# A change to a kernel

A Trainium2 kernel in Tile for eight cores. Each change is traced through the code before it is run; then its result is given, and at the end why.

## The inputs

From the reference program:

~~~python
D_MODEL = 1024
BATCH = 1
SEQ = 512
DEPTH = 2
HEAD_DIM = 64
NA_HEADS = 8
DIFF_HEADS = 4
GQA_Q_HEADS = 8
GQA_KV_HEADS = 2
BRANCH_WIDTH = 512
N_BRANCHES = 3
D_FF = 2816
GRID_W = 64
NA_WIN_ROWS = 8
NA_WIN_COLS = 16
WINDOW = 128
BLOCK = 128
T5_BUCKETS = 32
T5_MAX_DIST = 128
T5_HEADS = DIFF_HEADS + GQA_Q_HEADS
NEG_INF = -1e30
EPS = 1e-6
PROJ_SPLITS = (
    NA_HEADS * HEAD_DIM, NA_HEADS * HEAD_DIM, NA_HEADS * HEAD_DIM,
    DIFF_HEADS * 2 * HEAD_DIM, DIFF_HEADS * 2 * HEAD_DIM, DIFF_HEADS * 2 * HEAD_DIM,
    GQA_Q_HEADS * HEAD_DIM, GQA_KV_HEADS * HEAD_DIM, GQA_KV_HEADS * HEAD_DIM,
)
W_IN_COLS = sum(PROJ_SPLITS)
PROJ_OFFSETS = tuple(sum(PROJ_SPLITS[:i + 1]) for i in range(len(PROJ_SPLITS) - 1))
kernel_name = "hybrid_parallel_gated_encoder"
_drawn_inputs = setup_float32
def setup_float32(seed: int = 0) -> dict:
    key = jax.random.key(0)
    ks = jax.random.split(key, 16)
    def nrm(k, shape, scale):
        return jax.random.normal(k, shape, jnp.float32) * scale
    return {
        "x": nrm(ks[0], (BATCH, SEQ, D_MODEL), 1.0),
        "w_in": nrm(ks[1], (DEPTH, D_MODEL, W_IN_COLS), D_MODEL ** -0.5),
        "w_branch": nrm(ks[2], (DEPTH, N_BRANCHES, BRANCH_WIDTH, D_MODEL), BRANCH_WIDTH ** -0.5),
        "w_gate": nrm(ks[3], (DEPTH, D_MODEL, N_BRANCHES * D_MODEL), D_MODEL ** -0.5),
        "b_gate": nrm(ks[4], (DEPTH, N_BRANCHES * D_MODEL), 0.02),
        "w_o": nrm(ks[5], (DEPTH, D_MODEL, D_MODEL), D_MODEL ** -0.5),
        "norm_g": 1.0 + nrm(ks[6], (DEPTH, 3, D_MODEL), 0.02),
        "final_g": 1.0 + nrm(ks[7], (D_MODEL,), 0.02),
        "ffn_w_gate": nrm(ks[8], (DEPTH, 2, D_MODEL, D_FF), D_MODEL ** -0.5),
        "ffn_w_up": nrm(ks[9], (DEPTH, 2, D_MODEL, D_FF), D_MODEL ** -0.5),
        "ffn_w_down": nrm(ks[10], (DEPTH, 2, D_FF, D_MODEL), D_FF ** -0.5),
        "na_rpb": nrm(ks[11], (DEPTH, NA_HEADS, 2 * NA_WIN_ROWS - 1, 2 * NA_WIN_COLS - 1), 0.1),
        "diff_lambda": nrm(ks[12], (DEPTH, 4, HEAD_DIM), 0.1),
        "diff_subln_g": 1.0 + nrm(ks[13], (DEPTH, 2 * HEAD_DIM), 0.02),
        "gqa_sink": nrm(ks[14], (DEPTH, GQA_Q_HEADS), 0.5),
        "rel_bias_table": nrm(ks[15], (T5_BUCKETS, T5_HEADS), 0.1),
    }
def setup_float32(seed=0):
    import zlib
    import numpy as np
    out = dict(_drawn_inputs(seed))
    spreads = {}
    factors = {'b_gate': 8.0,
     'final_g': 2.855,
     'na_rpb': 6.242,
     'diff_lambda': 2.699,
     'diff_subln_g': 4.578,
     'gqa_sink': 8.0}
    for name, (base, spread) in spreads.items():
        noise = np.random.default_rng([zlib.crc32(name.encode()), seed]).standard_normal(out[name].shape)
        drawn = base * np.exp(spread * noise) if base else spread * noise
        out[name] = __import__('jax').numpy.asarray(drawn.astype(out[name].dtype))
    for name, factor in factors.items():
        out[name] = (out[name] * factor).astype(out[name].dtype)
    return out
def setup_inputs():
    return {k: jnp.asarray(v).astype(jnp.bfloat16) for k, v in setup_float32(0).items()}
~~~

## The kernel

This version passes the check below. Parts that the changes do not touch are left out, as marked.

~~~python
import math
import ml_dtypes
import numpy as np
from concourse import bass, mybir
BF = mybir.dt.bfloat16
F32 = mybir.dt.float32
ALU = mybir.AluOpType
ACT = mybir.ActivationFunctionType
GROUPS = [list(range(8))]
EPS = 1e-6
# ... lines 11 to 22 stand in the diff
        "ffn_w_down": (None, None, a, None),
        "w_branch": (None, None, None, a),
        "w_o": (None, None, a),
        "na_rpb": (None, a, None, None),
# ... lines 27 to 33 left out
def _consts():
    bf = ml_dtypes.bfloat16
    rel = np.arange(1024) - 511
    onehot = np.concatenate(
# ... lines 38 to 43 left out
    namask = np.concatenate([m64, m64], 0).astype(bf)
# ... lines 45 to 48 left out
def kernel(tc, ins, outs):
    nc = tc.nc
    v, sc, gp, te, sy = nc.vector, nc.scalar, nc.gpsimd, nc.tensor, nc.sync
    ident_np, onehot_np, namask_np, par_np = _consts()
    d_ident = nc.inline_tensor(ident_np, name="c_ident")
    d_onehot = nc.inline_tensor(onehot_np, name="c_onehot")
    d_namask = nc.inline_tensor(namask_np, name="c_namask")
# ... lines 56 to 62 stand in the diff
        tc.sbuf_pool(name="work", bufs=2) as sp,
        tc.psum_pool(name="ps", bufs=8) as pp,
        tc.manual_schedule(engines={ET.PE, ET.DVE, ET.Activation, ET.SP}),
    ):
        def psum(dtype=F32, n=512):
# ... lines 68 to 85 stand in the diff
                    mybir.DependencyInfo(mybir.DependencyClass.Sync, mybir.DependencyReason.DATA),
                    reason="bounded prefetch",
                )
            queue.append(i)
        wg, wu, wd = {}, {}, {}
        def load_ffn(l, i):
            g = wp.tile([128, 8, 352], BF, tag="wg", bufs=2, name=f"wg{l}{i}")
            u = wp.tile([128, 8, 352], BF, tag="wu", bufs=2, name=f"wu{l}{i}")
            d = wp.tile([128, 3, 1024], BF, tag="wd", bufs=2, name=f"wd{l}{i}")
            gs = ins["ffn_w_gate"][l, i].rearrange("(k p) m -> p k m", p=128)
            us = ins["ffn_w_up"][l, i].rearrange("(k p) m -> p k m", p=128)
# ... lines 97 to 111 stand in the diff
        v.memset(tabs[32:33, 0:1], 0.0)
        v.memset(tabs[32:33, 1:2], 1.0)
        sy.dma_start(out=tabs[0:32, 0:1], in_=ins["rel_bias_table"][:, bass.ds(pid // 2, 1)])
        sy.dma_start(out=tabs[0:32, 1:2], in_=ins["rel_bias_table"][:, bass.ds(pid + 4, 1)])
        lamw = kp.tile([128, 2, 4, 64], BF, name="lamw")
# ... lines 117 to 122 left out
        sy.dma_start(out=subg[:], in_=ins["diff_subln_g"][:, :].rearrange("l p -> p l"))
# ... lines 124 to 130 left out
        sy.dma_start(out=sinkr[:], in_=ins["gqa_sink"][:, :].rearrange("l o -> o l").broadcast_to([128, 2]))
        win, wgt, wac, wbb, wo = {}, {}, {}, {}, {}
        def load_attn(l, part):
            if part == 0:
                win[l] = wp.tile([128, 8, 768], BF, tag="win", name=f"win{l}")
            w, src = win[l], ins["w_in"][l]
# ... lines 137 to 154 left out
        def load_gate(l):
# ... lines 156 to 165 left out
        def load_out(l):
# ... lines 167 to 178 left out
        ones = kp.tile([128, 128], BF, name="ones")
        v.memset(ones[:], 1.0)
        inv = kp.tile([8, 1], BF, name="inv")
# ... lines 182 to 195 stand in the diff
            ) as cc:
                incs = []
                for sem, (d, s_, mode, pat) in zip(cc.sems, items):
# ... lines 199 to 225 stand in the diff
            row = sp.tile([1, HT], BF, tag=f"row{s}", bufs=1, name="row")
# ... lines 227 to 233 stand in the diff
                    ps[:, b : b + 1], lhsT=sg[:, b * 128 : (b + 1) * 128], rhs=inv[0:8, 0:1], start=True, stop=True
                )
            t = sp.tile([128, 2], F32, tag=f"rct{s}", bufs=1, name="rct")
            v.tensor_scalar(t[:], ps[:, 0:2], EPS, None, ALU.add)
            r = sp.tile([128, 2], F32, tag=f"rc{s}", name="rc")
            gp.tensor_tensor(r[:], t[:], mhalf[:, 0:2], ALU.pow)
            return r
        def rbc(s, rc):
            dg = sp.tile([128, HT], BF, tag=f"rdg{s}", bufs=1, name="rdg")
            for b in range(2):
                v.tensor_scalar(dg[:, b * 128 : (b + 1) * 128], ident[:], rc[:, b : b + 1], None, ALU.mult)
            ps = psum()
            te.matmul(ps[:, 0:HT], lhsT=ones[:], rhs=dg[:], start=True, stop=True)
# ... lines 247 to 257 stand in the diff
                te.matmul(ps[:, 0:HT], lhsT=ident[:], rhs=got[:, r_, :], start=r_ == 0, stop=r_ == 7)
            return ps
        def ffn_half(s, l, i, inp, pend):
            g, u, d = wg[l, i], wu[l, i], wd[l, i]
            banks, gus, sis, acts = [], [], [], []
            def up(j):
                m = MS[j]
                bank = psum()
# ... lines 266 to 285 left out
            def fin(j):
                m = MS[j]
                a = sp.tile([128, HT], BF, tag=f"act{s}{j}", bufs=1, name="act")
# ... lines 289 to 295 stand in the diff
                pend.red()
            gu(0)
            if pend:
                pend.upd()
# ... lines 300 to 309 stand in the diff
                for q in range(4):
                    for e in range(2):
                        c0 = (2 * q + e) * 128
                        for j in js:
                            te.matmul(
# ... lines 315 to 322 left out
            for q in range(4):
                dst = part[:, 2 * q : 2 * q + 2, :].rearrange("p e t -> p (e t)")
                if q == 3:
                    v.tensor_copy(dst[:, 0:HT], db[q][:, 0:HT])
                    sc.copy(dst[:, HT:512], db[q][:, HT:512])
                elif q == 1:
                    v.tensor_copy(dst, db[q][:])
                else:
                    sc.copy(dst, db[q][:])
# ... lines 332 to 344 stand in the diff
            return o
        nab, bdt, bgt, neglam, subs, hb, nsink, ebs, nraw = {}, None, None, {}, {}, {}, {}, {}, {}
        t5w = None
        def t5_vectors():
            for which, scr in ((0, scr_d), (1, scr_g)):
                vec = sp.tile([128, 1024], BF, tag=f"md{which}", bufs=1, name="vec")
                tb = tabs[:, which : which + 1].broadcast_to([33, 128])
                for hf in range(2):
                    ps = psum()
# ... lines 354 to 356 left out
        def t5_load():
# ... lines 358 to 363 left out
            sy.dma_start(
                out=bgt[:], in_=scr_g[383 : 383 + 128 * 1023].rearrange("(p j) -> p j", j=1023)[:, 0:384]
            )
        def t5_end():
            nonlocal bdt
# ... lines 369 to 401 stand in the diff
            sm = kp.tile([128, 2], F32, tag="lamsm", name="lamsm")
            v.tensor_reduce(sm[:], pr[:], mybir.AxisListType.X, ALU.add)
            ex = kp.tile([128, 2], F32, tag="lamex", name="lamex")
            sc.activation(ex[:], sm[:], ACT.Exp)
            nl = kp.tile([128, 1], F32, name=f"neglam{l}")
# ... lines 407 to 412 left out
            h_ = kp.tile([128, 3], F32, name=f"hb{l}")
            v.tensor_scalar(h_[:], bgr[:, l, :], 0.5, None, ALU.mult)
            hb[l] = h_
            ns = kp.tile([128, 1], F32, name=f"nsink{l}")
            v.tensor_scalar(ns[:], sinkr[:, l : l + 1], -1.0, None, ALU.mult)
# ... lines 418 to 424 stand in the diff
                out=out_s, in0=ps, in1=bias, scale=-0.125, scalar=init, op0=ALU.add, op1=ALU.min, accum_out=nm[:]
            )
            return nm
        def expo(out_s, n, nm, tag):
            p = sp.tile([128, 512], BF, tag="p" + tag, bufs=3, name="p")
            den = sp.tile([128, 1], F32, tag="den", bufs=12, name="den")
            sc.activation(p[:, 0:n], out_s[:, 0:n], ACT.Exp, bias=nm[:], scale=-1.0, accum_out=den[:])
            return p, den
        def diag(den, extra=None):
            ri = sp.tile([128, 1], F32, tag="ri", bufs=12, name="ri")
            v.reciprocal(ri[:], den[:])
            dg = sp.tile([128, 128], BF, tag="dg", bufs=8, name="dg")
            if extra is None:
                v.tensor_scalar(dg[:], ident[:], ri[:], None, ALU.mult)
# ... lines 439 to 445 stand in the diff
                    pt[:, kt * 128 : (kt + 1) * 128],
                    lhsT=p[:, kt * 128 : (kt + 1) * 128],
                    rhs=dg[:],
                    start=True,
# ... lines 450 to 456 stand in the diff
            kac = sp.tile([128, 512], BF, tag="kac", bufs=1, name="kac")
            kd = sp.tile([128, 512], BF, tag="kd", bufs=1, name="kd")
            vt = sp.tile([128, 4, 256], BF, tag="vt", bufs=1, name="vt")
            qa, qs, rs, rcs, b1s, b2s = {}, {}, {}, {}, {}, {}
            tg = {}
            def proj_bank(s, c0):
                bank = psum()
                for e in (1, 0):
                    for k in range(8):
                        te.matmul(
                            bank[:, e * HT : (e + 1) * HT],
                            lhsT=w[:, k, c0 + e * 128 : c0 + e * 128 + 128],
                            rhs=inp[s].xg[:, k, :],
                            start=k == 0,
                            stop=k == 7,
                        )
# ... lines 473 to 479 stand in the diff
                v.tensor_tensor(kd[:, s * HT : (s + 1) * HT], b2s[s][:, HT:512], rs[s][:], ALU.mult)
            def keep_kac(s):
                v.tensor_tensor(kac[:, s * HT : (s + 1) * HT], b1s[s][:, HT:512], rs[s][:], ALU.mult)
            def keep_qd(s):
                q = sp.tile([128, HT], BF, tag=f"qd{s}", bufs=1, name="qd")
                v.tensor_tensor(q[:], b2s[s][:, 0:HT], rs[s][:], ALU.mult)
                q0 = sp.tile([128, 128], BF, tag=f"q0{s}", bufs=1, name="q0")
                v.tensor_scalar(q0[:], q[:, 0:128], par[:, 0:1], None, ALU.mult)
                qs[s] = sp.tile([128, 128], BF, tag=f"qs{s}", bufs=1, name="qs")
                v.scalar_tensor_tensor(qs[s][:], q[:, 128:256], par[:, 1:2], q0[:], ALU.mult, ALU.add)
# ... lines 490 to 498 stand in the diff
                            lhsT=inp[s].xg[:, k, b * 128 : (b + 1) * 128],
                            rhs=w[:, k, 512:768],
# ... lines 501 to 507 stand in the diff
            gbank = {}
            def gate(s, b):
                ps = psum()
                for k in range(8):
                    te.matmul(
                        ps[:, 0:HT], lhsT=wgt[l][:, k, b, :], rhs=inp[s].xg[:, k, :], start=k == 0, stop=k == 7
                    )
                gbank[s, b] = ps
            def gate_out(s, b):
                gr = sp.tile([128, HT], F32, tag="gr", bufs=3, name="gr")
                v.tensor_tensor(gr[:], gbank[s, b][:, 0:HT], rs[s][:], ALU.mult)
                t_ = sp.tile([128, HT], F32, tag=f"tg{s}{b}", bufs=1, name="tg")
                sc.activation(t_[:], gr[:], ACT.Tanh, bias=hb[l][:, b : b + 1], scale=0.5)
                tg[s, b] = t_
            def one(out, lhsT, rhs):
                te.matmul(out, lhsT=lhsT, rhs=rhs, start=True, stop=True)
            def s_diff(out, s, c, k0, k1):
                one(out, qs[s][64 * c : 64 * c + 64, :], kd[64 * c : 64 * c + 64, k0:k1])
            def s_na(out, t, k0, k1):
                one(out, qa[t // 2][0:64, (t % 2) * 128 : (t % 2) * 128 + 128], kac[0:64, k0:k1])
            def s_gqa(out, t, k0, k1):
                one(out, qa[t // 2][64:128, (t % 2) * 128 : (t % 2) * 128 + 128], kac[64:128, k0:k1])
            def b_diff(s, k0, k1):
                return bdt[:, 256 - 256 * s + k0 : 256 - 256 * s + k1]
            def b_na(t, k0, k1):
                st = 7 - 2 * t + k0 // 64
                return nab[l][:, st : st + (k1 - k0) // 64, :].rearrange("p a b -> p (a b)")
            def b_gqa(t, k0, k1):
                o = 128 * (1 - t)
# ... lines 537 to 604 stand in the diff
                    for c, (p, dg) in enumerate(((e0[0], g0), (e1_[0], g1))):
                        te.matmul(
                            pt[:, kt * 128 : (kt + 1) * 128],
                            lhsT=p[:, kt * 128 : (kt + 1) * 128],
                            rhs=dg[:],
# ... lines 610 to 615 left out
            def pv_diff(ab):
# ... lines 617 to 625 left out
                sq = sp.tile([128, 128], BF, tag="dsq", name="dsq")
                ss = sp.tile([128, 1], F32, tag="dss", name="dss")
                sc.activation(sq[:], po[:, 0:128], ACT.Square, scale=128.0**-0.5, accum_out=ss[:])
                t1 = sp.tile([128, 1], F32, tag="dt1", name="dt1")
# ... lines 630 to 633 left out
            def sub_out(po):
                ob = sp.tile([128, 128], BF, tag="dob", name="dob")
                v.tensor_copy(ob[:], po[0][:, 0:128])
                return ob
            def sub_dd(po):
                dd = sp.tile([128, 128], BF, tag="ddg", name="ddg")
                v.tensor_scalar(dd[:], ident[:], po[1][:], None, ALU.mult)
                return dd
            def sub_send(s, ob, dd):
                pq = psum()
                te.matmul(pq[:, 0:128], lhsT=ob[:], rhs=dd[:], start=True, stop=True)
                dmsg = sp.tile([128, 128], BF, tag=f"dmsg{s}", bufs=1, name="dmsg")
                sc.activation(dmsg[:], pq[:, 0:128], ACT.Copy, scale=subs[l][:])
                yb = sp.tile([128, 8, 128], BF, tag=f"yb{s}", bufs=1, name="yb")
                bcasts(f"d{s}", [(yb[:], dmsg[:], "repeat", "R p f -> S p R f")])
                return yb
            def pv(py, half, b, pb, k0, nb_):
                r0, c0 = (0, 0) if half == 0 else (64, 192)
                for kt in range(nb_):
                    te.matmul(
# ... lines 654 to 657 left out
                        stop=kt == nb_ - 1,
                    )
            def y_send(s, py):
                ymsg = sp.tile([128, HT], BF, tag=f"ymsg{s}", bufs=1, name="ymsg")
                sc.copy(ymsg[:], py[:, 0:HT])
# ... lines 663 to 735 stand in the diff
                    te.matmul(
                        pa[:, 0:HT], lhsT=wac[l][0:64, r_, :], rhs=yac[0:64, r_, :], start=r_ == 0, stop=r_ == 7
                    )
                    te.matmul(
                        pc[:, 0:HT], lhsT=wac[l][64:128, r_, :], rhs=yac[64:128, r_, :], start=r_ == 0, stop=r_ == 7
# ... lines 741 to 756 left out
                mm = sp.tile([128, HT], BF, tag=f"mm{s}", bufs=1, name="mm")
                v.tensor_tensor(mm[:], ms[0][:], ms[2][:], ALU.add)
                md = sp.tile([128, 8, HT], BF, tag=f"md{s}", bufs=1, name="md")
                bcasts(f"m{s}", [(md[:], mm[:], "repeat", "R p f -> S p R f")])
                return md
            def out_mm(md):
                ps = psum()
# ... lines 764 to 803 stand in the diff
            na_end(l)
        for l in range(2):
            if l == 0:
                load_ffn(1, 0)
                load_out(1)
            cur = attention(l, cur, cur[1], 3 * l + 2)
            if l == 0:
# ... lines 811 to 825 stand in the diff
                if b == 0:
                    v.tensor_scalar(res[:], src, rc[:, b : b + 1], None, ALU.mult)
                else:
                    sc.activation(res[:], src, ACT.Copy, scale=rc[:, b : b + 1])
                t0 = s * HT + b * 128
                sy.dma_start(out=outs[0][0, t0 : t0 + 128, :], in_=res[:].rearrange("p r f -> p (r f)"))
~~~

## The check

Each version is built for the chip and then run in the instruction-level simulator with its race detector on. The run must end, and the outputs must be finite and agree with the reference within bounds. A version can fail by a data race, a semaphore race, a deadlock, NaN or inf, wrong values, a read of memory that it has not written, or a refusal by the build. The simulator fills memory that was never written with NaN and refuses most reads of bytes that still belong to an earlier tile. Tile gives a tile its slot at its first write; tiles of one tag take their slots in the order in which the code first writes them, while other ready work may be reordered; a deadlock over slots is found when the kernel is built.

## Change 1, to the kernel above

~~~diff
--- before.py
+++ after.py
@@ -11,12 +11,11 @@
 HT = 256
 NEG = -1e30
 DEPTH = 3
+FREE = 22
 ET = mybir.EngineType
 def input_shard_spec():
     a = ("core_a", "core_b", "hbm")
     return {
-        "x": (None, None, a),
-        "norm_g": (None, None, a),
         "final_g": (a,),
         "ffn_w_gate": (None, None, None, a),
         "ffn_w_up": (None, None, None, a),
@@ -56,7 +55,8 @@
     d_par = nc.inline_tensor(par_np, name="c_par")
     scr_d = nc.dram_tensor("scr_d", (128 * 1024 + 1024,), BF)
     scr_g = nc.dram_tensor("scr_g", (128 * 1024 + 1024,), BF)
-    scr_n = [nc.dram_tensor(f"scr_n{l}", (128 * 2048,), BF) for l in range(2)]
+    REP = 132
+    scr_n = [nc.dram_tensor(f"scr_n{l}", (REP * 465,), BF) for l in range(2)]
     with (
         tc.sbuf_pool(name="wts", bufs=1) as wp,
         tc.sbuf_pool(name="keep", bufs=1) as kp,
@@ -68,18 +68,24 @@
             return pp.tile([128, n], dtype, tag="ps", name="ps")
         def bc_cols(ap, n):
             return ap.unsqueeze(1).broadcast_to([ap.shape[0], n, ap.shape[1]])
-        pid = sy.partition_id()
+        xa = [sp.tile([128, 2, 1024], BF, tag=f"got{s}", bufs=1, name="xa") for s in range(2)]
+        def load_x(s):
+            sy.dma_start(
+                out=xa[s][:], in_=ins["x"][0, s * HT : (s + 1) * HT, :].rearrange("(b p) f -> p b f", p=128)
+            )
+        load_x(0)
         ident = kp.tile([128, 128], BF, name="ident")
-        sy.dma_start(out=ident[:], in_=d_ident[:, :])
-        xin = kp.tile([128, 4, 128], BF, name="xin")
-        sy.dma_start(out=xin[:], in_=ins["x"][0].rearrange("(b p) f -> p b f", p=128))
-        graw = kp.tile([128, 7], BF, name="graw")
-        sy.dma_start(out=graw[:, 0:6], in_=ins["norm_g"][:, :, :].rearrange("l i p -> p (l i)"))
-        sy.dma_start(out=graw[:, 6:7], in_=ins["final_g"][:].unsqueeze(1))
+        sc.dma_start(out=ident[:], in_=d_ident[:, :])
+        grow = kp.tile([8, 128], BF, name="grow")
+        sc.dma_start(out=grow[:], in_=ins["norm_g"][0, 0].rearrange("(k p) -> k p", p=128))
+        onehot = kp.tile([33, 1024], BF, name="onehot")
+        sc.dma_start(out=onehot[:], in_=d_onehot[:, :])
+        namask = kp.tile([128, 64], BF, name="namask")
+        sc.dma_start(out=namask[:], in_=d_namask[:, :])
         queue = []
         def wdma(out, in_):
             i = sy.dma_start(out=out, in_=in_)
-            if len(queue) >= DEPTH:
+            if len(queue) >= FREE:
                 tc.add_manual_dep(
                     i.ins,
                     queue[-DEPTH].ins.name,
@@ -97,15 +103,21 @@
             for w, ws in ((g, gs), (u, us)):
                 for q in range(0, 8, 2):
                     wdma(w[:, q : q + 2, :], ws[:, q : q + 2, :])
+            if l == 0 and i == 0:
+                load_x(1)
             for k in range(2):
                 wdma(d[:, k, :], ins["ffn_w_down"][l, i, k * 128 : k * 128 + 128, :])
             wdma(d[0:96, 2, :], ins["ffn_w_down"][l, i, 256:352, :])
             wg[l, i], wu[l, i], wd[l, i] = g, u, d
         load_ffn(0, 0)
-        onehot = kp.tile([33, 1024], BF, name="onehot")
-        sy.dma_start(out=onehot[:], in_=d_onehot[:, :])
-        namask = kp.tile([128, 64], BF, name="namask")
-        sy.dma_start(out=namask[:], in_=d_namask[:, :])
+        pid = sy.partition_id()
+        xin = kp.tile([128, 4, 128], BF, name="xin")
+        sy.dma_start(
+            out=xin[:], in_=ins["x"][0][:, bass.ds(pid * 128, 128)].rearrange("(b p) f -> p b f", p=128)
+        )
+        graw = kp.tile([7, 128], BF, name="graw")
+        sy.dma_start(out=graw[0:6, :], in_=ins["norm_g"][:, :, bass.ds(pid * 128, 128)].rearrange("l i p -> (l i) p"))
+        sy.dma_start(out=graw[6:7, :], in_=ins["final_g"][:].unsqueeze(0))
         par = kp.tile([128, 2], F32, name="par")
         sy.dma_start(out=par[:], in_=d_par[bass.ds(pid, 1), :].broadcast_to([128, 2]))
         tabs = kp.tile([33, 2], BF, name="tabs")
@@ -182,14 +194,61 @@
         v.memset(inv[:], 1.0 / 1024)
         mhalf = kp.tile([128, 2], F32, name="mhalf")
         v.memset(mhalf[:], -0.5)
+        xres = [kp.tile([128, HT], F32, name=f"xres{s}") for s in range(2)]
         g32 = kp.tile([128, 7], F32, name="g32")
-        v.tensor_copy(g32[:], graw[:])
-        xres = [kp.tile([128, HT], F32, name=f"xres{s}") for s in range(2)]
-        for s in range(2):
+        hg32 = kp.tile([128, 7], F32, name="hg32")
+        xgo = {}
+        class Half:
+            pass
+        def own_x():
+            ps = psum(BF, 1024)
+            te.transpose(ps[:, 0:7], graw[:], ident[0:7, 0:7])
+            v.tensor_copy(g32[:], ps[:, 0:7])
+            v.tensor_scalar(hg32[:], g32[:], 0.5, None, ALU.mult)
             pt = psum(BF, 1024)
-            for b in range(2):
-                te.transpose(pt[:, b * 128 : (b + 1) * 128], xin[:, 2 * s + b, :], ident[:])
-            v.tensor_copy(xres[s][:], pt[:, 0:HT])
+            for b in range(4):
+                te.transpose(pt[:, b * 128 : (b + 1) * 128], xin[:, b, :], ident[:])
+            for s in range(2):
+                sc.copy(xres[s][:], pt[:, s * HT : (s + 1) * HT])
+                next_xg(s, 1)
+        def next_xg(s, gi):
+            t = sp.tile([128, HT], F32, tag=f"xgo{s}", bufs=1, name="xgo")
+            v.tensor_scalar(t[:], xres[s][:], g32[:, gi : gi + 1], None, ALU.mult)
+            xgo[s] = t
+        gk = kp.tile([128, 8], F32, name="gk")
+        def first_g():
+            ps = psum(BF, 1024)
+            te.transpose(ps[:, 0:8], grow[:], ident[0:8, 0:8])
+            v.tensor_copy(gk[:], ps[:, 0:8])
+        def first(s):
+            o = Half()
+            def turn_x():
+                o.bank = [psum(BF, 1024) for _ in range(2)]
+                for k in range(8):
+                    for b in range(2):
+                        c0 = (k % 4) * HT + b * 128
+                        te.transpose(
+                            o.bank[k // 4][:, c0 : c0 + 128], xa[s][:, b, k * 128 : (k + 1) * 128], ident[:]
+                        )
+            def scale_x():
+                o.xg = sp.tile([128, 8, HT], BF, tag=f"xg{s}", bufs=1, name="xg")
+                for k in range(8):
+                    src = o.bank[k // 4][:, (k % 4) * HT : (k % 4 + 1) * HT]
+                    if k % 2 == 0:
+                        v.tensor_scalar(o.xg[:, k, :], src, gk[:, k : k + 1], None, ALU.mult)
+                    else:
+                        sc.activation(o.xg[:, k, :], src, ACT.Copy, scale=gk[:, k : k + 1])
+            def norm_x():
+                ss = sp.tile([128, 2], F32, tag=f"rct{s}", bufs=1, name="ss")
+                for b in range(2):
+                    junk = sp.tile([128, 1024], BF, tag=f"yac{s}", bufs=1, name="junk")
+                    sc.activation(junk[:], xa[s][:, b, :], ACT.Square, scale=1.0 / 32, accum_out=ss[:, b : b + 1])
+                t = sp.tile([128, 2], F32, tag=f"rcu{s}", bufs=1, name="rcu")
+                gp.tensor_scalar(t[:], ss[:], EPS, None, ALU.add)
+                o.rc = sp.tile([128, 2], F32, tag=f"rc{s}", name="rc")
+                gp.tensor_tensor(o.rc[:], t[:], mhalf[:, 0:2], ALU.pow)
+            o.red, o.upd, o.ssq = turn_x, scale_x, norm_x
+            return o
         def bcasts(stream, items):
             with tc.collective(
                 replica_groups=GROUPS, shared_outs=[d for d, *_ in items], sems=len(items), stream=stream
@@ -199,27 +258,23 @@
                     incs.append(cc.remote_dma_broadcast_einops(d, s_, remote_sem=sem, **{mode: pat}))
                 for sem, inc, (d, *_) in zip(cc.sems, incs, items):
                     cc.wait_inc(sem, inc, acquire=[d])
-        def send_x(s, gi, o):
+        def add_term(s, gi, o, src):
+            msg = sp.tile([128, HT], BF, tag=f"msg{s}", bufs=1, name="msg")
+            v.scalar_tensor_tensor(msg[:], src, hg32[:, gi : gi + 1], xgo[s][:], ALU.mult, ALU.add)
             if gi == 6:
-                return send_final(s, o)
-            msg = sp.tile([128, HT], BF, tag=f"msg{s}", bufs=1, name="msg")
-            v.tensor_scalar(msg[:], xres[s][:], g32[:, gi : gi + 1], None, ALU.mult)
+                pt = psum(BF, 1024)
+                for b in range(2):
+                    te.transpose(pt[:, b * 128 : (b + 1) * 128], msg[:, b * 128 : (b + 1) * 128], ident[:])
+                on = sp.tile([128, HT], BF, tag=f"on{s}", bufs=1, name="on")
+                v.tensor_copy(on[:], pt[:, 0:HT])
+                msg = on
+            o.xg = sp.tile([128, 8, HT], BF, tag=f"xg{s}", bufs=1, name="xg")
+            bcasts(f"x{s}", [(o.xg[:], msg[:], "repeat", "R p f -> S p R f")])
+            v.scalar_tensor_tensor(xres[s][:], src, 0.5, xres[s][:], ALU.mult, ALU.add)
             o.sq = sp.tile([128, HT], BF, tag=f"sq{s}", bufs=1, name="sq")
             sc.activation(o.sq[:], xres[s][:], ACT.Square)
-            o.xg = sp.tile([128, 8, HT], BF, tag=f"xg{s}", bufs=1, name="xg")
-            bcasts(f"x{s}", [(o.xg[:], msg[:], "repeat", "R p f -> S p R f")])
-        def send_final(s, o):
-            xo = sp.tile([128, HT], BF, tag=f"msg{s}", bufs=1, name="xo")
-            v.tensor_scalar(xo[:], xres[s][:], g32[:, 6:7], None, ALU.mult)
-            o.sq = sp.tile([128, HT], BF, tag=f"sq{s}", bufs=1, name="sqo")
-            sc.activation(o.sq[:], xres[s][:], ACT.Square)
-            pt = psum(BF, 1024)
-            for b in range(2):
-                te.transpose(pt[:, b * 128 : (b + 1) * 128], xo[:, b * 128 : (b + 1) * 128], ident[:])
-            on = sp.tile([128, HT], BF, tag=f"on{s}", bufs=1, name="on")
-            v.tensor_copy(on[:], pt[:, 0:HT])
-            o.xg = sp.tile([128, 8, HT], BF, tag=f"xg{s}", bufs=1, name="od")
-            bcasts(f"x{s}", [(o.xg[:], on[:], "repeat", "R p f -> S p R f")])
+            if gi < 6:
+                next_xg(s, gi + 1)
         def send_q(s, o):
             ps = psum()
             te.matmul(ps[0:1, 0:HT], lhsT=ones[:, 0:1], rhs=o.sq[:], start=True, stop=True)
@@ -227,7 +282,10 @@
             sc.copy(row[:], ps[0:1, 0:HT])
             o.sg = sp.tile([8, HT], BF, tag=f"sg{s}", bufs=1, name="sg")
             bcasts(f"q{s}", [(o.sg[:], row[:], "repeat", "R p f -> S (R p) f")])
-        def rcol(s, sg):
+        def rcol(s, o):
+            if hasattr(o, "rc"):
+                return o.rc
+            sg = o.sg
             ps = psum()
             for b in range(2):
                 te.matmul(
@@ -247,11 +305,10 @@
             r = sp.tile([128, HT], F32, tag=f"r{s}", name="r")
             sc.copy(r[:], ps[:, 0:HT])
             return r
-        def x_update(s, ps):
-            v.scalar_tensor_tensor(xres[s][:], ps[:, 0:HT], 0.5, xres[s][:], ALU.mult, ALU.add)
+        scrap = kp.tile([128, 1], F32, name="scrap")
+        def warm_table(func):
+            sc.activation(scrap[:], mhalf[:, 0:1], func)
         MS = (128, 128, 96)
-        class Half:
-            pass
         def reduce_mm(got):
             ps = psum()
             for r_ in range(8):
@@ -289,7 +346,7 @@
                 v.tensor_tensor(a[0:m], sis[j][0:m], gus[j][0:m, 1, :], ALU.mult)
                 acts.append(a)
             up(0)
-            rc = rcol(s, inp.sg)
+            rc = rcol(s, inp)
             up(1)
             r = rbc(s, rc)
             if pend:
@@ -300,10 +357,10 @@
             up(2)
             gu(1)
             fin(0)
+            fin(1)
             if pend:
                 pend.ssq()
             gu(2)
-            fin(1)
             fin(2)
             db = [psum() for _ in range(4)]
             for js in ((0, 1), (2,)):
@@ -332,13 +389,22 @@
             got = sp.tile([128, 8, HT], BF, tag=f"got{s}", bufs=1, name="got")
             bcasts(f"a{s}", [(got[:], part[:], "rearrange", "R p S f -> S p R f")])
             return got
-        def tail(s, gi, mm):
+        def tail(s, gi, mm, got=None):
             o = Half()
             def red():
-                o.ps = mm()
+                if mm:
+                    o.ps = mm()
             def upd():
-                x_update(s, o.ps)
-                send_x(s, gi, o)
+                if mm:
+                    add_term(s, gi, o, o.ps[:, 0:HT])
+                    return
+                t4 = sp.tile([128, 4, HT], BF, tag="yac0", bufs=1, name="t4")
+                v.tensor_tensor(t4[:], got[:, 0:4, :], got[:, 4:8, :], ALU.add)
+                t2 = sp.tile([128, 2, HT], F32, tag="yac1", bufs=1, name="t2")
+                v.tensor_tensor(t2[:], t4[:, 0:2, :], t4[:, 2:4, :], ALU.add)
+                t1 = sp.tile([128, HT], F32, tag="yb0", bufs=1, name="t1")
+                v.tensor_tensor(t1[:], t2[:, 0, :], t2[:, 1, :], ALU.add)
+                add_term(s, gi, o, t1[:])
             def ssq():
                 send_q(s, o)
             o.red, o.upd, o.ssq = red, upd, ssq
@@ -369,33 +435,28 @@
             bdt = kp.tile([128, 768], BF, name="bdt")
             v.tensor_scalar(bdt[:], t5w[:, 128:896], par[:, 0:1], None, ALU.mult)
             v.scalar_tensor_tensor(bdt[:], t5w[:, 0:768], par[:, 1:2], bdt[:], ALU.mult, ALU.add)
-        def na_fill(l):
-            eb = sp.tile([128, 16, 128], BF, tag=f"yac{l}", bufs=1, name="eb")
-            v.memset(eb[:], 0.0)
-            src = ins["na_rpb"][l, 0]
-            for up in range(2):
-                sy.dma_start(
-                    out=eb[64 * up : 64 * up + 64, up : up + 15, 48:79],
-                    in_=src.unsqueeze(0).broadcast_to([64, 15, 31]),
-                )
-            ebs[l] = eb
         def na_store(l):
             sy.dma_start(
-                out=scr_n[l][:].rearrange("(p j) -> p j", j=2048), in_=ebs[l][:].rearrange("p a b -> p (a b)")
+                out=scr_n[l][:].rearrange("(r j) -> r j", j=465),
+                in_=ins["na_rpb"][l, 0].rearrange("a b -> (a b)").unsqueeze(0).broadcast_to([REP, 465]),
             )
         def na_load(l):
-            raw = sp.tile([128, 16, 64], BF, tag=f"yb{l}", bufs=1, name="nraw")
+            raw = sp.tile([128, 528], BF, tag=f"yb{l}", bufs=1, name="nraw")
             for up in range(2):
-                base = up * 64 * 2048 + 63
-                view = scr_n[l][base : base + 64 * 2047].rearrange("(p j) -> p j", j=2047)
+                base = 480 - 31 * up
                 sy.dma_start(
-                    out=raw[64 * up : 64 * up + 64, 0:15, :],
-                    in_=view[:, 0 : 15 * 128].rearrange("p (a b) -> p a b", b=128)[:, :, 0:64],
+                    out=raw[64 * up : 64 * up + 64, 0:498],
+                    in_=scr_n[l][base : base + 64 * 929].rearrange("(p j) -> p j", j=929)[:, 0:498],
                 )
             nraw[l] = raw
         def na_end(l):
             nb = kp.tile([128, 15, 64], BF, name=f"nb{l}")
-            v.scalar_tensor_tensor(nb[:], nraw[l][:, 0:15, :], 8.0, bc_cols(namask[:], 15), ALU.mult, ALU.add)
+            for c0 in (0, 31, 62):
+                n = min(31, 64 - c0)
+                win_ = nraw[l][:, c0 : c0 + 465].rearrange("p (a b) -> p a b", b=31)[:, :, 0:n]
+                v.scalar_tensor_tensor(
+                    nb[:, :, c0 : c0 + n], win_, 8.0, bc_cols(namask[:, c0 : c0 + n], 15), ALU.mult, ALU.add
+                )
             nab[l] = nb
             pr = kp.tile([128, 2, 64], F32, tag="lampr", name="lampr")
             v.tensor_tensor(pr[:], lamw[:, l, 0:4:2, :], lamw[:, l, 1:4:2, :], ALU.mult)
@@ -418,7 +479,7 @@
             nsink[l] = ns
         sx_g = [kp.tile([128, 400], F32, name=f"sxg{t}") for t in range(4)]
         def score_tile(name):
-            return sp.tile([128, 512], F32, tag="sx", bufs=5, name=name)
+            return sp.tile([128, 512], F32, tag="sx", bufs=4, name=name)
         def ttr(ps, bias, init, out_s):
             nm = sp.tile([128, 1], F32, tag="nm", bufs=16, name="nm")
             v.tensor_tensor_reduce(
@@ -439,7 +500,7 @@
             else:
                 v.tensor_scalar(dg[:], ident[:], ri[:], extra, ALU.mult, ALU.mult)
             return dg
-        def turn(p, dg, nb_, tag):
+        def turn(p, dg, nb_, tag, eng=None):
             pt = psum()
             for kt in range(nb_):
                 te.matmul(
@@ -450,7 +511,7 @@
                     stop=True,
                 )
             pb = sp.tile([128, 512], BF, tag="pt" + tag, bufs=3, name="pt")
-            sc.copy(pb[:, 0 : nb_ * 128], pt[:, 0 : nb_ * 128])
+            (eng or sc.copy)(pb[:, 0 : nb_ * 128], pt[:, 0 : nb_ * 128])
             return pb
         def attention(l, inp, pend, next_gi):
             w = win[l]
@@ -473,7 +534,7 @@
                 return bank
             def proj(s):
                 b2s[s] = proj_bank(s, 256)
-                rcs[s] = rcol(s, inp[s].sg)
+                rcs[s] = rcol(s, inp[s])
                 b1s[s] = proj_bank(s, 0)
                 rs[s] = rbc(s, rcs[s])
             def keep_kd(s):
@@ -490,9 +551,12 @@
             def keep_qa(s):
                 qa[s] = sp.tile([128, HT], BF, tag=f"qac{s}", bufs=1, name="qac")
                 v.tensor_tensor(qa[s][:], b1s[s][:, 0:HT], rs[s][:], ALU.mult)
-            def values(s):
-                bv = psum()
-                for b in range(2):
+            bvs = {}
+            def values(s, bs=(0, 1)):
+                if s not in bvs:
+                    bvs[s] = psum()
+                bv = bvs[s]
+                for b in bs:
                     for k in range(8):
                         te.matmul(
                             bv[:, b * 256 : (b + 1) * 256],
@@ -501,7 +565,7 @@
                             start=k == 0,
                             stop=k == 7,
                         )
-                for b in range(2):
+                for b in bs:
                     sc.activation(
                         vt[:, 2 * s + b, :], bv[:, b * 256 : (b + 1) * 256], ACT.Copy, scale=rcs[s][:, b : b + 1]
                     )
@@ -537,68 +601,6 @@
                 return bgt[:, o + k0 : o + k1]
             GK = ((0, 256), (0, 384), (128, 512), (256, 512))
             BIG = 1e30
-            proj(0)
-            if pend:
-                pend.red()
-            keep_kd(0)
-            if pend:
-                pend.upd()
-            values(0)
-            keep_qd(0)
-            keep_kac(0)
-            keep_qa(0)
-            if pend:
-                pend.ssq()
-            gate(0, 0)
-            for t in range(4):
-                n = GK[t][1] - GK[t][0]
-                v.tensor_copy(sx_g[t][:, n : n + 1], nsink[l][:])
-            e1, e2, e3, e4 = psum(), psum(), psum(), psum()
-            s_diff(e1[:, 0:256], 0, 0, 0, 256)
-            s_diff(e2[:, 0:256], 0, 1, 0, 256)
-            s_na(e1[:, 256:512], 0, 0, 256)
-            s_gqa(e2[:, 256:512], 0, 0, 256)
-            s_na(e3[:, 0:256], 1, 0, 256)
-            s_gqa(e4[:, 0:256], 1, 0, 256)
-            xd = [score_tile("sxd") for _ in range(2)]
-            xn = [score_tile("sxn") for _ in range(2)]
-            nd0 = ttr(e1[:, 0:256], b_diff(0, 0, 256), BIG, xd[0][:, 0:256])
-            nd1 = ttr(e2[:, 0:256], b_diff(0, 0, 256), BIG, xd[1][:, 0:256])
-            nn0 = ttr(e1[:, 256:512], b_na(0, 0, 256), BIG, xn[0][:, 0:256])
-            ng0 = ttr(e2[:, 256:512], b_gqa(0, 0, 256), nsink[l][:], sx_g[0][:, 0:256])
-            nn1 = ttr(e3[:, 0:256], b_na(1, 0, 256), BIG, xn[1][:, 0:256])
-            ng1 = ttr(e4[:, 0:256], b_gqa(1, 0, 256), nsink[l][:], sx_g[1][:, 0:256])
-            eg0 = expo(sx_g[0], 257, ng0, "g")
-            gate(0, 1)
-            gate_out(0, 0)
-            gate(0, 2)
-            gate_out(0, 1)
-            gg0 = diag(eg0[1])
-            gate_out(0, 2)
-            proj(1)
-            keep_kd(1)
-            keep_kac(1)
-            l1, l2, l3 = psum(), psum(), psum()
-            values(1)
-            s_diff(l1[:, 0:256], 0, 0, 256, 512)
-            s_diff(l2[:, 0:256], 0, 1, 256, 512)
-            s_na(l1[:, 256:512], 0, 256, 512)
-            s_gqa(l2[:, 256:384], 1, 256, 384)
-            s_na(l3[:, 0:256], 1, 256, 512)
-            nd0 = ttr(l1[:, 0:256], b_diff(0, 256, 512), nd0[:], xd[0][:, 256:512])
-            ed0 = expo(xd[0], 512, nd0, "d")
-            nd1 = ttr(l2[:, 0:256], b_diff(0, 256, 512), nd1[:], xd[1][:, 256:512])
-            ed1 = expo(xd[1], 512, nd1, "d")
-            nn0 = ttr(l1[:, 256:512], b_na(0, 256, 512), nn0[:], xn[0][:, 256:512])
-            en0 = expo(xn[0], 512, nn0, "n")
-            gd0 = diag(ed0[1])
-            nn1 = ttr(l3[:, 0:256], b_na(1, 256, 512), nn1[:], xn[1][:, 256:512])
-            en1 = expo(xn[1], 512, nn1, "n")
-            gd1 = diag(ed1[1], neglam[l][:])
-            ng1 = ttr(l2[:, 256:384], b_gqa(1, 256, 384), ng1[:], sx_g[1][:, 256:384])
-            eg1 = expo(sx_g[1], 385, ng1, "g")
-            gn0 = diag(en0[1])
-            gate(1, 0)
             def turn_diff(e0, g0, e1_, g1):
                 pt = psum()
                 for kt in range(4):
@@ -663,73 +665,6 @@
                 yac = sp.tile([128, 8, HT], BF, tag=f"yac{s}", bufs=1, name="yac")
                 bcasts(f"y{s}", [(yac[:], ymsg[:], "repeat", "R p f -> S p R f")])
                 return yac
-            td = turn_diff(ed0, gd0, ed1, gd1)
-            tg0 = turn(eg0[0], gg0, 2, "g")
-            keep_qd(1)
-            tn0 = turn(en0[0], gn0, 4, "n")
-            gn1 = diag(en1[1])
-            keep_qa(1)
-            gg1 = diag(eg1[1])
-            pod = pv_diff(td)
-            ps_d = [psum(), psum()]
-            for c in range(2):
-                s_diff(ps_d[c][:], 1, c, 0, 512)
-            py = psum()
-            tn1 = turn(en1[0], gn1, 4, "n")
-            pv(py, 1, 0, tg0, 0, 2)
-            pv(py, 0, 0, tn0, 0, 4)
-            ob = sub_out(pod)
-            xd = [score_tile("sxd") for _ in range(2)]
-            nd0 = ttr(ps_d[0][:], b_diff(1, 0, 512), BIG, xd[0][:])
-            ed0 = expo(xd[0], 512, nd0, "d")
-            tg1 = turn(eg1[0], gg1, 3, "g")
-            pv(py, 0, 1, tn1, 0, 4)
-            dd = sub_dd(pod)
-            nd1 = ttr(ps_d[1][:], b_diff(1, 0, 512), BIG, xd[1][:])
-            ed1 = expo(xd[1], 512, nd1, "d")
-            yb0 = sub_send(0, ob, dd)
-            pv(py, 1, 1, tg1, 0, 3)
-            yac0 = y_send(0, py)
-            ps_n, ps_g = [psum(), psum()], [psum(), psum()]
-            s_na(ps_n[0][:], 2, 0, 512)
-            s_gqa(ps_g[0][:, 0:384], 2, 128, 512)
-            s_na(ps_n[1][:], 3, 0, 512)
-            s_gqa(ps_g[1][:, 0:256], 3, 256, 512)
-            xn = [score_tile("sxn") for _ in range(2)]
-            nn0 = ttr(ps_n[0][:], b_na(2, 0, 512), BIG, xn[0][:])
-            en0 = expo(xn[0], 512, nn0, "n")
-            gd0 = diag(ed0[1])
-            gd1 = diag(ed1[1], neglam[l][:])
-            nn1 = ttr(ps_n[1][:], b_na(3, 0, 512), BIG, xn[1][:])
-            en1 = expo(xn[1], 512, nn1, "n")
-            td = turn_diff(ed0, gd0, ed1, gd1)
-            ng0 = ttr(ps_g[0][:, 0:384], b_gqa(2, 128, 512), nsink[l][:], sx_g[2][:, 0:384])
-            eg0 = expo(sx_g[2], 385, ng0, "g")
-            gn0 = diag(en0[1])
-            ng1 = ttr(ps_g[1][:, 0:256], b_gqa(3, 256, 512), nsink[l][:], sx_g[3][:, 0:256])
-            eg1 = expo(sx_g[3], 257, ng1, "g")
-            gn1 = diag(en1[1])
-            gate(1, 1)
-            pod = pv_diff(td)
-            tn0 = turn(en0[0], gn0, 4, "n")
-            gg0 = diag(eg0[1])
-            ob = sub_out(pod)
-            tn1 = turn(en1[0], gn1, 4, "n")
-            gg1 = diag(eg1[1])
-            py = psum()
-            tg0 = turn(eg0[0], gg0, 3, "g")
-            pv(py, 0, 0, tn0, 0, 4)
-            dd = sub_dd(pod)
-            tg1 = turn(eg1[0], gg1, 2, "g")
-            pv(py, 0, 1, tn1, 0, 4)
-            yb1 = sub_send(1, ob, dd)
-            pv(py, 1, 0, tg0, 1, 3)
-            pv(py, 1, 1, tg1, 2, 2)
-            yac1 = y_send(1, py)
-            gate_out(1, 0)
-            gate_out(1, 1)
-            gate(1, 2)
-            gate_out(1, 2)
             def branches(s, yac, yb):
                 pa, pc, pb_ = psum(), psum(), psum()
                 for r_ in range(8):
@@ -764,40 +699,179 @@
                 for r_ in range(8):
                     te.matmul(ps[:, 0:HT], lhsT=wo[l][:, r_, :], rhs=md[:, r_, :], start=r_ == 0, stop=r_ == 7)
                 return ps
+            proj(0)
+            if pend:
+                pend.red()
+            keep_kd(0)
+            if pend:
+                pend.upd()
+            values(0)
+            keep_qd(0)
+            keep_kac(0)
+            keep_qa(0)
+            if pend:
+                pend.ssq()
+            gate(0, 0)
+            for t in range(4):
+                n = GK[t][1] - GK[t][0]
+                v.tensor_copy(sx_g[t][:, n : n + 1], nsink[l][:])
+            e1, e2, e3, e4 = psum(), psum(), psum(), psum()
+            s_diff(e1[:, 0:256], 0, 0, 0, 256)
+            s_diff(e2[:, 0:256], 0, 1, 0, 256)
+            s_na(e1[:, 256:512], 0, 0, 256)
+            s_gqa(e2[:, 256:512], 0, 0, 256)
+            s_na(e3[:, 0:256], 1, 0, 256)
+            s_gqa(e4[:, 0:256], 1, 0, 256)
+            xd = [score_tile("sxd") for _ in range(2)]
+            xn = [score_tile("sxn") for _ in range(2)]
+            nd0 = ttr(e1[:, 0:256], b_diff(0, 0, 256), BIG, xd[0][:, 0:256])
+            nd1 = ttr(e2[:, 0:256], b_diff(0, 0, 256), BIG, xd[1][:, 0:256])
+            nn0 = ttr(e1[:, 256:512], b_na(0, 0, 256), BIG, xn[0][:, 0:256])
+            ng0 = ttr(e2[:, 256:512], b_gqa(0, 0, 256), nsink[l][:], sx_g[0][:, 0:256])
+            nn1 = ttr(e3[:, 0:256], b_na(1, 0, 256), BIG, xn[1][:, 0:256])
+            ng1 = ttr(e4[:, 0:256], b_gqa(1, 0, 256), nsink[l][:], sx_g[1][:, 0:256])
+            eg0 = expo(sx_g[0], 257, ng0, "g")
+            gate(0, 1)
+            gate_out(0, 0)
+            gate_out(0, 1)
+            gg0 = diag(eg0[1])
+            proj(1)
+            keep_kd(1)
+            keep_kac(1)
+            values(1, (0,))
+            l1, l2, l3 = psum(), psum(), psum()
+            s_diff(l1[:, 0:256], 0, 0, 256, 512)
+            s_diff(l2[:, 0:256], 0, 1, 256, 512)
+            s_na(l1[:, 256:512], 0, 256, 512)
+            s_gqa(l2[:, 256:384], 1, 256, 384)
+            s_na(l3[:, 0:256], 1, 256, 512)
+            keep_qd(1)
+            nd0 = ttr(l1[:, 0:256], b_diff(0, 256, 512), nd0[:], xd[0][:, 256:512])
+            ed0 = expo(xd[0], 512, nd0, "d")
+            nd1 = ttr(l2[:, 0:256], b_diff(0, 256, 512), nd1[:], xd[1][:, 256:512])
+            ed1 = expo(xd[1], 512, nd1, "d")
+            values(1, (1,))
+            keep_qa(1)
+            nn0 = ttr(l1[:, 256:512], b_na(0, 256, 512), nn0[:], xn[0][:, 256:512])
+            en0 = expo(xn[0], 512, nn0, "n")
+            ps_d = [psum(), psum()]
+            for c in range(2):
+                s_diff(ps_d[c][:], 1, c, 0, 512)
+            tg0 = turn(eg0[0], gg0, 2, "g")
+            gd0 = diag(ed0[1])
+            nn1 = ttr(l3[:, 0:256], b_na(1, 256, 512), nn1[:], xn[1][:, 256:512])
+            gd1 = diag(ed1[1], neglam[l][:])
+            en1 = expo(xn[1], 512, nn1, "n")
+            gate(0, 2)
+            ng1 = ttr(l2[:, 256:384], b_gqa(1, 256, 384), ng1[:], sx_g[1][:, 256:384])
+            eg1 = expo(sx_g[1], 385, ng1, "g")
+            td = turn_diff(ed0, gd0, ed1, gd1)
+            gn0 = diag(en0[1])
+            xd = [score_tile("sxd") for _ in range(2)]
+            nd0 = ttr(ps_d[0][:], b_diff(1, 0, 512), BIG, xd[0][:])
+            ps_n, ps_g = [None, None], [None, None]
+            ps_n[0] = psum()
+            s_na(ps_n[0][:], 2, 0, 512)
+            tn0 = turn(en0[0], gn0, 4, "n")
+            gn1 = diag(en1[1])
+            gg1 = diag(eg1[1])
+            pod = pv_diff(td)
+            ed0 = expo(xd[0], 512, nd0, "d")
+            tn1 = turn(en1[0], gn1, 4, "n", v.tensor_copy)
+            ob = sub_out(pod)
+            nd1 = ttr(ps_d[1][:], b_diff(1, 0, 512), BIG, xd[1][:])
+            dd = sub_dd(pod)
+            tg1 = turn(eg1[0], gg1, 3, "g")
+            ed1 = expo(xd[1], 512, nd1, "d")
+            py = psum()
+            pv(py, 1, 0, tg0, 0, 2)
+            pv(py, 0, 0, tn0, 0, 4)
+            pv(py, 0, 1, tn1, 0, 4)
+            yb0 = sub_send(0, ob, dd)
+            pv(py, 1, 1, tg1, 0, 3)
+            yac0 = y_send(0, py)
+            xn = [score_tile("sxn") for _ in range(2)]
+            nn0 = ttr(ps_n[0][:], b_na(2, 0, 512), BIG, xn[0][:])
+            en0 = expo(xn[0], 512, nn0, "n")
+            ps_n[1], ps_g[0], ps_g[1] = psum(), psum(), psum()
+            s_na(ps_n[1][:], 3, 0, 512)
+            s_gqa(ps_g[0][:, 0:384], 2, 128, 512)
+            s_gqa(ps_g[1][:, 0:256], 3, 256, 512)
+            gd0 = diag(ed0[1])
+            gd1 = diag(ed1[1], neglam[l][:])
+            nn1 = ttr(ps_n[1][:], b_na(3, 0, 512), BIG, xn[1][:])
+            en1 = expo(xn[1], 512, nn1, "n")
+            gate(1, 0)
+            gate_out(0, 2)
+            td = turn_diff(ed0, gd0, ed1, gd1)
+            ng0 = ttr(ps_g[0][:, 0:384], b_gqa(2, 128, 512), nsink[l][:], sx_g[2][:, 0:384])
+            eg0 = expo(sx_g[2], 385, ng0, "g")
+            gn0 = diag(en0[1])
+            ng1 = ttr(ps_g[1][:, 0:256], b_gqa(3, 256, 512), nsink[l][:], sx_g[3][:, 0:256])
+            eg1 = expo(sx_g[3], 257, ng1, "g")
+            gate(1, 1)
+            gn1 = diag(en1[1])
+            pod = pv_diff(td)
+            tn0 = turn(en0[0], gn0, 4, "n")
+            gg0 = diag(eg0[1])
+            ob = sub_out(pod)
+            gg1 = diag(eg1[1])
+            tn1 = turn(en1[0], gn1, 4, "n", v.tensor_copy)
+            tg0 = turn(eg0[0], gg0, 3, "g")
+            dd = sub_dd(pod)
+            tg1 = turn(eg1[0], gg1, 2, "g")
             md0 = branches(0, yac0, yb0)
+            py = psum()
+            pv(py, 0, 0, tn0, 0, 4)
+            yb1 = sub_send(1, ob, dd)
+            pv(py, 0, 1, tn1, 0, 4)
+            pv(py, 1, 0, tg0, 1, 3)
+            pv(py, 1, 1, tg1, 2, 2)
+            yac1 = y_send(1, py)
+            gate_out(1, 0)
+            gate_out(1, 1)
+            gate(1, 2)
+            gate_out(1, 2)
+            t0 = tail(0, next_gi, lambda: out_mm(md0))
+            t0.red()
+            t0.upd()
             md1 = branches(1, yac1, yb1)
-            t0 = tail(0, next_gi, lambda: out_mm(md0))
+            t0.ssq()
             t1 = tail(1, next_gi, lambda: out_mm(md1))
-            for t in (t0, t1):
-                t.red()
-                t.upd()
-                t.ssq()
+            t1.red()
+            t1.upd()
+            t1.ssq()
+            warm_table(ACT.Silu)
             return [t0, t1]
-        def start(s):
-            o = Half()
-            send_x(s, 0, o)
-            send_q(s, o)
-            return o
-        cur = [start(s) for s in range(2)]
-        na_fill(0)
-        na_fill(1)
-        load_attn(0, 0)
-        na_store(0)
-        na_store(1)
-        load_attn(0, 1)
-        na_load(0)
-        na_load(1)
-        load_out(0)
-        def ffn(l, i, cur, pend, gi, between=None):
+        def ffn(l, i, cur, pend, gi, between=None, pe=False):
             got = ffn_half(0, l, i, cur[0], pend)
-            ta = tail(0, gi, lambda: reduce_mm(got))
+            ta = tail(0, gi, None, got)
             if between:
                 between()
             got_b = ffn_half(1, l, i, cur[1], ta)
-            return [ta, tail(1, gi, lambda: reduce_mm(got_b))]
-        cur = ffn(0, 0, cur, None, 1, t5_vectors)
+            if pe:
+                return [ta, tail(1, gi, lambda: reduce_mm(got_b))]
+            return [ta, tail(1, gi, None, got_b)]
+        def second():
+            own_x()
+            t5_vectors()
+        first_g()
+        cur = [first(0), first(1)]
+        cur[0].red()
+        cur[0].upd()
+        cur[0].ssq()
+        warm_table(ACT.Silu)
+        for l in range(2):
+            na_store(l)
+        load_attn(0, 0)
+        load_attn(0, 1)
+        for l in range(2):
+            na_load(l)
+        cur = ffn(0, 0, cur, cur[1], 1, second, pe=True)
+        warm_table(ACT.Exp)
+        load_gate(0)
         t5_load()
-        load_gate(0)
+        load_out(0)
         load_ffn(0, 1)
         t5_end()
         for l in range(2):
@@ -811,15 +885,16 @@
                 load_attn(1, 0)
                 load_attn(1, 1)
                 load_gate(1)
-            cur = ffn(l, 1, cur, None, 3 * l + 3)
+            cur = ffn(l, 1, cur, None, 3 * l + 3, pe=l == 1)
             if l == 0:
                 load_ffn(1, 1)
-                cur = ffn(1, 0, cur, cur[1], 4)
+                cur = ffn(1, 0, cur, cur[1], 4, pe=True)
+                warm_table(ACT.Exp)
         cur[1].red()
         cur[1].upd()
         cur[1].ssq()
         for s in range(2):
-            rc = rcol(s, cur[s].sg)
+            rc = rcol(s, cur[s])
             for b in range(2):
                 res = sp.tile([128, 8, 128], BF, tag=("yac", "md")[s] + str(b), bufs=1, name="res")
                 src = cur[s].xg[:, :, b * 128 : (b + 1) * 128]
~~~

### Trace

1. Hunks in order.
- Input spec: `x` and `norm_g` lose their sharding; `FREE = 22` is added.
- `scr_n[l]` shrinks to `REP * 465` = 132*465 = 61380 elements.
- Loads: `xa` (tag `got{s}`) and `grow` are new, `onehot` and `namask` move; `wdma` compares with `FREE`; `xin` and `graw` use `pid`.
- `first(s)`, `own_x` and `next_xg` are new, with tags `xgo{s}`, `xg{s}`, `yac{s}`, `rct{s}`, `rcu{s}` and `rc{s}`.
- `add_term` replaces `send_x`, `send_final` and `x_update`.
- `rcol` takes `o`; `warm_table` writes `scrap`.
- `tail` gains a vector reduction with tiles `t4` (tag `yac0`), `t2` (tag `yac1`) and `t1` (tag `yb0`).
- `na_fill` goes; `na_load` makes `raw` (tag `yb{l}`, 528 columns); `na_end` reads three windows.
- Tag `sx` drops to 4 buffers; `turn` takes `eng`; `values` is split; attention is reordered.
- The driver: `first`, `na_store`, `na_load`, `ffn(0, 0, …, second, pe=True)`, then `t5_load`, `t5_end` and `na_end`.

2. Full inputs. `xin` reads `ins["x"][0][:, bass.ds(pid * 128, 128)]`, 128 columns of a 1024-column tensor, with largest start 7*128 = 896. `graw[0:6]` takes the same slice of `norm_g`, and `graw[6:7]` takes the sharded `final_g`, 128 long. `grow` takes 1024 values as 8 by 128. Row k of `grow` transposed gives `gk[:, k]`, matching feature block k in `turn_x`. Shapes agree.

3. Do the small transposes write legal PSUM? `te.transpose(ps[:, 0:7], graw[:], ident[0:7, 0:7])` has an odd count of 2-byte elements. The Trainium skill's PSUM page says an unpaired last slot is completed with zero, so column 7 receives zero. Only `ps[:, 0:7]` is read afterwards. Closed.

4. `scr_n` indexing. `na_load` with `up=0` spans from 480 through 480 + 64*929 = 59936, below 61380. Row p, column j reads 480 + 929p + j; since 929 = 2*465 - 1, modulo 465 that is 15 - p + j. With j = 31a + c this is entry (a, c - p + 15). The removed form read `eb` at column 63 - p + c, minus 48, also c - p + 15. For `up=1` the base drops by 31, one row, as the old `up : up + 15` offset did. Is the wrapped entry at a = 0, `up=1` used? `st = 7 - 2 * t` is at least 1 for t = 3, so it is not. Columns outside 0..30 rely on `namask`, and the wrapped values there are finite.

5. Does `na_end` read past the written 498 columns? For c0 = 62, n = 2, the last index is 62 + 14*31 + 1 = 497. For c0 = 31 it is 31 + 434 + 30 = 495. All are written, and the 528-wide tile holds the slice 62:527. Closed.

6. `xa` shares tag `got{s}` with the later `got`. Its readers are `turn_x` and `norm_x`. For s = 0 they run before `ffn`; for s = 1 they run as `pend` in `ffn_half(0, …)`. `got0` is first written at the end of half 0 and `got1` at the end of half 1. The readers precede. `junk` takes `yac0` and `yac1` and has no reader, so it frees them before `t4` and `t2`. Since `na_fill` no longer occupies those tags, they are free in ffn(0,0).

7. Tag `yb0` in the same call. `na_load(0)` writes `raw = sp.tile([128, 528], BF, tag=f"yb{l}", bufs=1, name="nraw")`, so the single `yb0` slot is taken before `cur = ffn(0, 0, cur, cur[1], 1, second, pe=True)`. Its last reader is `win_ = nraw[l][:, c0 : c0 + 465]` in `na_end(0)`, which stands after `t5_end()`, after that `ffn` returns.

8. Does ffn(0,0) write another `yb0` tile? `ffn` always makes `ta = tail(0, gi, None, got)`, whatever `pe` is; `pe` selects only the second tail. `ffn_half(1, l, i, cur[1], ta)` reaches `pend.upd()` with `mm` None, so it runs `t1 = sp.tile([128, HT], F32, tag="yb0", bufs=1, name="t1")` and `v.tensor_tensor(t1[:], t2[:, 0, :], t2[:, 1, :], ALU.add)`. That is the second first-write in tag `yb0` and needs the slot of `nraw[0]`.

9. Can `nraw[0]` be released first? Its release needs the three `v.scalar_tensor_tensor` calls of `na_end(0)` on the Vector engine. The write of `t1` is on the same engine and earlier in the code. `tc.manual_schedule(engines={ET.PE, ET.DVE, ET.Activation, ET.SP})` names that engine, which points to its order being the written one. So `t1` waits for a release that comes only from instructions queued behind it. Slot demand is 2, slots are 1.

10. Is another read of `nraw` printed, or another `na_end` call earlier? The only call is in the loop after `t5_end()`. Between `na_load` and that loop nothing frees `nraw[0]`. A free reordering of the Vector engine could escape, since `na_end` does not read `t1`, but the manual schedule speaks against it.

11. Did the old code have the same overlap? It put `nraw` in `yb{l}` too, but the first half's tail used `reduce_mm` in PSUM, and the next printed `yb` tile was `sub_send` inside attention, after `na_end`. The conflict is new.

12. `add_term` for that same tail. `xgo[0]` and `hg32` are written in `own_x`, called through `second` between the halves, before `ta.upd`. `src` may be PSUM with one SBUF tensor and a pointer scalar, which a Vector instruction may take. `xg0` is rewritten only after half 0 has read it. Closed.

13. Attention tags. `sx` with 4 buffers: the fifth tile, the second `xd[0]`, is written after `ed0` and `ed1` have read the first pair; the next `xn` follows `en0` and `en1`. PSUM: around `l1, l2, l3` the live banks are `b1s[1]`, `b2s[1]`, `bv` and three score banks, 6 of 8. `ps_d` comes after `keep_qd(1)`, `keep_qa(1)` and both `values` parts, which free three. `gate(0, 2)` holds one bank until `gate_out(0, 2)`. No cycle shows there.

14. Split `values`: the `start=True` for b = 1 clears only written-bits of the bank, not data, by the Trainium skill's PSUM page, and the b = 0 group is already stopped. Its result stands.

15. Pool engine operands: `gp.tensor_scalar(t[:], ss[:], …)` and the `ALU.pow` use SBUF only, which the Trainium skill requires for that engine. `turn`'s `v.tensor_copy` reads PSUM into SBUF, which is legal.

16. Weighing. The only fault found is the `yb0` slot: `nraw[0]` holds it until `na_end(0)`, while `t1` on the same in-order engine needs it earlier. It does not depend on timing. The forecast is a slot deadlock found when the kernel is built, before any value can be compared; the remaining doubt is whether Vector work may be moved ahead.

Verdict before the run: it deadlocks (chance of passing: 9 in 100).

### Result

The version deadlocked.

~~~text
concourse.bass_interp.DeadlockException: Deadlock detected!
Tile t1_466 (needed by I-467, InstTensorTensor from kernel.py::406) is waiting for a slot of tag 'yb0' of pool 'work' (bufs=1); all of that tag's slots are held by nraw_228.
Tile wd10_637 (needed by I-646, InstDMACopy from kernel.py::87) is waiting for a slot of tag 'wd' of pool 'wts' (bufs=2); all of that tag's slots are held by wd00_121, wd01_584.
If the tiles on a line above must be live at the same time, raise bufs= for their tag or give some of them another tag.
Core 0, ins I-469, InstTensorScalarPtr from kernel.py::263 deadlocked waiting for instruction I-467, InstTensorTensor from kernel.py::406 to complete in instruction I-469
Core 0, ins I-474, InstRemoteDMABroadcastHostgenTriggerAnt from kernel.py::258 deadlocked waiting for instruction I-469, InstTensorScalarPtr from kernel.py::263 to complete in instruction I-474
Core 0, ins I-475, InstRemoteWaitInc from kernel.py::260 deadlocked waiting for instruction I-474, InstRemoteDMABroadcastHostgenTriggerAnt from kernel.py::258 to complete in instruction I-475
Core 0, ins I-476, InstTensorScalarPtr from kernel.py::273 deadlocked waiting for instruction I-467, InstTensorTensor from kernel.py::406 to complete in instruction I-476
Core 0, ins I-476, InstTensorScalarPtr from kernel.py::273 deadlocked waiting for instruction I-469, InstTensorScalarPtr from kernel.py::263 to start in instruction I-476
Core 0, ins I-478, InstActivation from kernel.py::275 deadlocked waiting for instruction I-476, InstTensorScalarPtr from kernel.py::273 to complete in instruction I-478
Core 0, ins I-480, InstTensorScalarPtr from kernel.py::216 deadlocked waiting for instruction I-476, InstTensorScalarPtr from kernel.py::273 to complete in instruction I-480
Core 0, ins I-499, InstTensorTensor from kernel.py::336 deadlocked waiting for instruction I-480, InstTensorScalarPtr from kernel.py::216 to start in instruction I-499
[cut]
~~~

## Trying a fix

Steps 7 to 10 found it. The message's `t1_466`, needed by I-467, wants the single `yb0` slot that `nraw_228` holds. The separate `wd10_637` line likely follows from the stopped half. `t1` must leave `yb0`; `gr` has its exact shape and is otherwise printed only in attention's `gate_out`.

~~~diff
--- before.py
+++ after.py
@@ -403,5 +403,5 @@
                 t2 = sp.tile([128, 2, HT], F32, tag="yac1", bufs=1, name="t2")
                 v.tensor_tensor(t2[:], t4[:, 0:2, :], t4[:, 2:4, :], ALU.add)
-                t1 = sp.tile([128, HT], F32, tag="yb0", bufs=1, name="t1")
+                t1 = sp.tile([128, HT], F32, tag="gr", bufs=3, name="t1")
                 v.tensor_tensor(t1[:], t2[:, 0, :], t2[:, 1, :], ALU.add)
                 add_term(s, gi, o, t1[:])
~~~

`t1` no longer needs a release from `na_end(0)`. Its two readers, the Vector calls in `add_term`, follow at once, and each `gr` tile of `gate_out` is read by its `ACT.Tanh` call. The shape and count of `gr` stay, so space does not grow. The `wd` wait should go once half 1 finishes. The reordered attention, with its PSUM and `sx` slots, was not reached in the trace of the failure and remains the main risk. Chance of passing: 80 in 100.

The patched version passed the check.

The run confirms that moving `t1` out of `yb0` cures the fault for the check; the patched version was not run on a chip. It adds no waits on `na_end(0)` and keeps the Vector reduction and the early load of `nraw`. The `wd` wait cleared too, as the try had called likely, and no failure hidden in the reordered attention appeared. No other printed place needs mending: `t4` and `t2` take tags whose earlier `junk` tiles have no reader left to come.

## Why change 1 failed

Tile gives a tile its slot at its first write, and tiles of one tag take slots in code order. No reader of a `bufs=1` holder may therefore wait for the next first write in its tag, whether through data or by standing behind it on an in-order engine. Here the readers in `na_end(0)` stand behind the write of `t1` on the Vector engine, which is scheduled in the written order under `tc.manual_schedule`. Before the change the tail summed through `reduce_mm` in PSUM and asked for no `yb0` slot, so the early load of `nraw` was harmless.

On a chip. The build stops while the instructions are being ordered, so no program exists and nothing reaches a chip.

The trace in hindsight. Steps 7 to 9 decided it and hold. Step 9 inferred the Vector order from `manual_schedule`, and steps 10 and 16 left open that Vector work might move ahead; the result settles that it did not here. Step 4's reliance on `namask` rested on left-out lines. Its reach of 59936 within 61380, step 5's last index 497 and step 13's six of eight banks hold on recount. Since the patched version passes with one tile's tag and its `bufs` altered, the doubts of steps 2 to 6 and 12 to 15 produced no further failure in the simulator.

To carry over. When a change gives a new temporary an existing `bufs=1` tag, list every holder of that tag at each call of the function, and check that none of the holder's readers depends on the new write or stands behind it, or behind work that waits for it, on an in-order engine. A reader on another engine is fine if it can finish without that write.
